# A change to a kernel

A Trainium2 kernel in raw Bass. Each change is traced through the code before it is run; then its result is given, and at the end why.

## The inputs

From the reference program:

~~~python
D_MODEL = 1024
BATCH = 1
SEQ = 512
DEPTH = 2
N_MIXERS = 2
RMS_EPS = 1e-6
LN_EPS = 1e-5
CHUNK = 128
A_WIDTH = 2 * D_MODEL
A_GROUPS = 8
A_GROUP_DIM = A_WIDTH // A_GROUPS
B_WIDTH = 3 * D_MODEL // 2
B_HEADS = 12
B_HEAD_DIM = B_WIDTH // B_HEADS
CONV_WIDTH = 4
RG_C = 8.0
N_A_LAYERS = (DEPTH + 1) // 2
N_B_LAYERS = DEPTH // 2
DEPTH_2 = 1
N_MEM = 256
EPS = 1e-6
FOX_HEADS = 8
FOX_HEAD_DIM = 64
FOX_WIDTH = FOX_HEADS * FOX_HEAD_DIM
Q_BLOCK = 128
GDN_HEADS = 4
GDN_HEAD_DIM = 128
GDN_WIDTH = GDN_HEADS * GDN_HEAD_DIM
CHUNK_2 = 64
MIX_WIDTH = FOX_WIDTH + GDN_WIDTH
IN_PROJ_SIZES = (FOX_WIDTH, FOX_WIDTH, FOX_WIDTH, FOX_HEADS,
                 GDN_WIDTH, GDN_WIDTH, GDN_WIDTH, GDN_WIDTH, GDN_HEADS, GDN_HEADS)
IN_PROJ_WIDTH = sum(IN_PROJ_SIZES)
SPLIT_POINTS = tuple(np.cumsum(IN_PROJ_SIZES)[:-1].tolist())
MEM_HEADS = 4
MEM_HEAD_DIM = D_MODEL // MEM_HEADS
D_FF = 2816
FFN_RESIDUAL_WEIGHT = 0.5
_drawn_inputs = setup_inputs
def setup_inputs(seed=0):
    out = dict(first_inputs(seed))
    for name, value in second_inputs(seed + 1).items():
        if name != "x":
            out[name + "_2"] = value
    return out
def setup_inputs(seed=0):
    import zlib
    import numpy as np
    out = dict(_drawn_inputs(seed))
    spreads = {}
    factors = {'a_ln_w': 3.056,
     'a_ln_b': 7.842,
     'b_gate_a_b': 8.0,
     'b_gate_x_b': 8.0,
     'ffn1_pre_norm_2': 3.209,
     'ffn1_post_norm_2': 4.552,
     'gdn_out_norm_2': 5.106,
     'mix_post_norm_2': 4.205,
     'mem_pre_norm_2': 4.91,
     'mem_kv_norm_2': 3.409,
     'mem_post_norm_2': 17.773,
     'ffn2_pre_norm_2': 87.209,
     'ffn2_post_norm_2': 158.943}
    for name, (base, spread) in spreads.items():
        noise = np.random.default_rng([zlib.crc32(name.encode()), seed]).standard_normal(out[name].shape)
        drawn = base * np.exp(spread * noise) if base else spread * noise
        out[name] = __import__('jax').numpy.asarray(drawn.astype(out[name].dtype))
    for name, factor in factors.items():
        out[name] = (out[name] * factor).astype(out[name].dtype)
    return out
~~~

## The kernel

This version passes the check below. Parts that the changes do not touch are left out, as marked.

~~~python
from contextlib import ExitStack
import numpy as np
import concourse.bass as bass
from concourse import mybir
F32 = mybir.dt.float32
F32R = mybir.dt.float32r
I32 = mybir.dt.int32
ALU = mybir.AluOpType
ACT = mybir.ActivationFunctionType
AX = mybir.AxisListType
P = 128
SEQ = 512
TOK = SEQ // P
D = 1024
KD = D // P
# ... lines 16 to 35 left out
VEC_SIZES = (
# ... lines 37 to 39 left out
    ("gconv", 4 * 3 * GH), ("out_norm", 1), ("mem_pre", KD), ("mem_kv", KD), ("mem_post", KD),
    ("ffn2_pre", KD), ("ffn2_post", KD), ("small_bias", 1), ("a_log", 1),
# ... lines 42 to 55 left out
PHASES = [
# ... lines 57 to 61 left out
    Phase("ffn2_up", 22, 16), Phase("ffn2_down", 8, 22),
# ... lines 63 to 66 left out
    for ph in phases:
        ph.base = base
        base += ph.rounds
        assert ph.rounds % 2 == 0
def rounds(eng, ph, body, step=None, last_apart=False):
    before = step.n if step else 0
    for parity in range(2):
        body(parity, parity, 0)
    if ph.rounds > 2:
        per_pair = step.n - before if step else 0
        if ph.rounds // 2 - last_apart > 1:
            with eng.Fori(1, ph.rounds // 2 - last_apart) as pair:
                if per_pair:
                    step.at = pair * per_pair + before
                for parity in range(2):
                    body(pair * 2 + parity, parity, pair)
        if step:
            assert step.n == before + 2 * per_pair, "a pair's steps differ from the peeled pair's"
            step.at = step.n = before + per_pair * (ph.rounds // 2)
        if last_apart:
            for parity in range(2):
                body(ph.rounds - 2 + parity, parity, ph.rounds // 2 - 1)
def wait_alone(eng, sem, value, passed):
    eng.wait_ge(sem, value)
    if not isinstance(value, int):
        eng.sem_inc(passed, 1)
def _members(kind, *parts):
    return [(f"{name}_{kind}", n) for name, n in parts]
STATS = ("s0", 1), ("s1", 1), ("s2", 1), ("s2b", 1), ("m", 1), ("f1", 1), ("s3", 1), ("mx", 1), ("s4", 1), ("mo", 1), ("s5", 1), ("f2", 1)
SPLITS = ("s0", KD), ("s1", KD), ("s2", KD), ("m", KD), ("s3", KD), ("m2", KD), ("s4", KD), ("s5", KD)
SQUARES = ("s0", KD), ("s1", KD), ("s2", 2 * KD), ("m", KD), ("s3", KD), ("s4", KD), ("s5", KD)
# ... lines 98 to 104 stand in the diff
    *(_members(kind, *FFNS) for kind in ("tg", "tu", "y", "yh", "yl")),
    _members("sg", *FFNS[1:]), _members("neg", ("lam", 1), ("rows", 1)), _members("exp", ("lam", 1), ("rows", 1)),
    *(_members(kind, ("gl", 2 * GH), ("go", GH)) for kind in ("sq", "sums", "diags", "spread", "scaled")),
    *([(f"b_{b}", n * KB), (f"g_{g}", n * 3 * GH)] for b, g, n in (("xb", "xb", 1), ("xc0", "c0", 1), ("taps", "taps", 2), ("xc", "conv", 1))),
    *(_members(kind, ("fx", FOXH * TOK), ("ma", MH * TOK)) for kind in ("s", "nm", "e", "p", "t", "pt")),
    [("causal", 2), ("masks", 26)], [("b_thg", KB), ("g_th", 4 * GH)], [("b_sg", KB), ("fx_r", FOXH * TOK)],
    [("raw_first0", 16), ("mem_in", 32)], [("raw_first1", 16), ("stored", 16 * KD)],
    [("fx_o", FOXH), ("ma_o", 2 * MH)], [("fx_hi", FOXH // 2), ("ma_hi", 2 * MH)], [("fx_lo", FOXH // 2), ("ma_lo", 2 * MH)],
]
class Sems:
    def __init__(self, nc, ctx):
        self.nc, self.ctx, self.made, self.key, self.start = nc, ctx, {}, {}, {}
        for members in SHARED:
            total = 0
            for name, n in members:
                self.key[name], self.start[name] = members[0][0], total
                total += n
    def __call__(self, name):
        key = self.key.get(name, name)
        if key not in self.made:
            self.made[key] = self.ctx.enter_context(self.nc.semaphore(key))
        return self.made[key]
    def due(self, name, value):
        return self(name), value + self.start.get(name, 0)
class Chain:
    def __init__(self, eng, sem):
        self.eng, self.sem, self.at, self.n = eng, sem, 0, 0
    def __call__(self, instruction):
        instruction.then_inc(self.sem, 1)
        self.at = self.at + 1
        self.n += 1
        self.eng.wait_ge(self.sem, self.at)
def first(r):
    return isinstance(r, int) and r == 0
def build(nc, dram, out, phases=PHASES, dump=None):
# ... lines 140 to 142 left out
    with ctx:
# ... lines 144 to 149 left out
        F = place("branch_out", 32, [KD, SEQ])
        YAT = 48
# ... lines 152 to 155 left out
        RB = place("rms_rows", 202, [SEQ])
# ... lines 157 to 164 left out
        PS = [ctx.enter_context(nc.psum_tensor(f"bank{i}", [P, SEQ], F32))[:, :] for i in range(8)]
        S = Sems(nc, ctx)
# ... lines 167 to 186 left out
        Y_H = place("ffn_y_hi", YAT, [KF, SEQ], F32R)
        Y_L = place("ffn_y_lo", YAT + 44, [KF, SEQ], F32R)
        def sp_loads(sp):
            for ph in phases:
                src = dram[ph.name]
                def body(r, parity, pair, ph=ph, src=src):
                    if isinstance(r, int) and ph.base + r == 0:
                        at = 0
                        for j, n in enumerate(ph.units):
                            sp.dma_start(RAW[:, 0, at:at + n, :].rearrange("p t n -> p (t n)"), src[0][:, at * P:(at + n) * P]).then_inc(S(f"raw_first{j}"), 16)
                            at += n
                        return
                    if not (isinstance(r, int) and ph.base + r < 2):
                        sp.wait_ge(units_ready, 4 * (ph.base - 1) + 4 * r)
                    sp.dma_start(RAW[:, parity, 0:ph.tiles, :].rearrange("p t n -> p (t n)"), src[r]).then_inc(S(f"raw{parity}"), 16)
                rounds(sp, ph, body)
        def split_unit(pool, ph, r, j, parity):
            n, at = ph.units[j], sum(ph.units[:j])
            hi, lo = WH[:, SLOT[j]:SLOT[j] + n, :], WL[:, SLOT[j]:SLOT[j] + n, :]
            raw = RAW[:, parity, at:at + n, :]
            if not (isinstance(r, int) and ph.base + r == 0):
                wait(pool, units_used, 4 * (ph.base - 1) + j + 1 + 4 * r)
            nc.gpsimd.tensor_scalar(hi, raw, 1.0, 0.0, ALU.mult, ALU.add).then_inc(S("units_hi"), 1)
            pool.wait_ge(*due("units_hi", 4 * ph.base + j + 1 + 4 * r))
            nc.gpsimd.tensor_tensor(lo, raw, hi.bitcast(F32), ALU.subtract).then_inc(units_ready, 1)
        def loaded(pool, ph, parity, pair):
            pool.wait_ge(*due(f"raw{parity}", pair * 16 + (8 * ph.base + 16 * parity)))
        def pool_split(pool):
            for ph in phases:
                if ph.name == "gdn_qkv":
# ... lines 217 to 223 stand in the diff
                    pool_causal_mask(pool)
                elif ph.name == "mix_out":
# ... lines 226 to 234 stand in the diff
                    for j in range(4):
# ... lines 236 to 243 stand in the diff
            for j in js:
                pe.wait_ge(units_ready, ph.used(r, j))
                for t in range(ph.units[j]):
                    if ready:
                        ready(k)
                    wh, wl = WH[:, SLOT[j] + t, :], WL[:, SLOT[j] + t, :]
                    nc.tensor.matmul(ps, wh, xh[:, k, :], start=k == 0, stop=False)
                    nc.tensor.matmul(ps, wl, xh[:, k, :], start=False, stop=False)
                    last = nc.tensor.matmul(ps, wh, xl[:, k, :], start=False, stop=k == last_k)
                    k += 1
                last.then_inc(units_used, 1)
        def tile_pair(pe, ph, banks, xh, xl, ready):
            for k in range(KD):
                ready(k)
                for i in range(2):
                    j, t = 2 * i + k // 4, k % 4
                    if t == 0:
                        pe.wait_ge(units_ready, ph.used(0, j))
                    wh, wl = WH[:, SLOT[j] + t, :], WL[:, SLOT[j] + t, :]
                    nc.tensor.matmul(banks[i], wh, xh[:, k, :], start=k == 0, stop=False)
                    nc.tensor.matmul(banks[i], wl, xh[:, k, :], start=False, stop=False)
                    last = nc.tensor.matmul(banks[i], wh, xl[:, k, :], start=False, stop=k == KD - 1)
                    if j == 0 and t == 3:
                        last.then_inc(units_used, 1)
            last.then_inc(units_used, 3)
        def token_tiles(pe, ph, r, parity, banks, xh, xl, ready=None, free=None):
            for j in range(4):
                k = 4 * parity + j
                pe.wait_ge(units_ready, ph.used(r, j))
                if ready:
# ... lines 274 to 292 left out
        def pe_spread(pe, name, diag, ps, n=SEQ):
            pe.wait_ge(*due(f"{name}_diag", 1))
            nc.tensor.matmul(ps[:, 0:n], ONES[:, :], diag, start=True, stop=True).then_inc(S(f"{name}_rows"), 1)
# ... lines 296 to 307 left out
        def dve_column(dve, step, name, ps, width, eps, n=TOK, col=None):
# ... lines 309 to 314 left out
        def dve_diag(dve, step, name, diag, n=TOK, at=0):
            col = bank_cols(n, at)
            nc.vector.tensor_tensor(
                diag.rearrange("p (a b) -> p a b", b=P),
                IDENT[:, :].unsqueeze(1).to_broadcast([P, n, P]),
                col.unsqueeze(2).to_broadcast([P, n, P]), ALU.mult).then_inc(S(f"{name}_diag"), 1)
        def act_split(act, name, k, parity, src, gain, ready, sq_scales=(None,)):
# ... lines 322 to 329 left out
        def dve_split(dve, name, k, parity, src, gain, accs):
# ... lines 331 to 333 left out
            for q, acc in enumerate(accs):
# ... lines 335 to 337 left out
                if first(k):
# ... lines 339 to 344 left out
        def act_rows(act, name, ps, dst, n=SEQ):
            wait(act, *due(f"{name}_rows", 1))
            nc.scalar.activation(dst, ps[:, 0:n], ACT.Copy).then_inc(S(f"{name}_rb"), 1)
# ... lines 348 to 379 left out
        def pe_a_v(pe):
            def body(r, parity, pair):
                def ready(k):
                    if isinstance(r, int) and r < 2:
                        pe.wait_ge(*due("s0_lo", k + 1))
                def free(i):
                    if not isinstance(r, int):
                        pe.wait_ge(*due("a_v_free", pair * 4 + (i - 3)))
                token_tiles(pe, PV, r, parity, PS[0:4], XH, XL, ready, free)
                if first(r):
                    pe.wait_ge(*due("ones", 1))
                    pe_sum(pe, "s0", ACC, PS[7])
                elif isinstance(r, int):
                    pe_spread(pe, "s0", DIAG, PS[6])
            rounds(pe, PV, body)
        def act_a_v(act):
            def body(r, parity, pair):
                if parity:
                    if isinstance(r, int):
                        wait(act, *due("s0_diag", 1))
                    wait(act, units_used, PV.used(r, 3))
                    for i in range(TOK):
                        nc.scalar.activation(A_V[:, i, bass.ds(pair * SEQ, SEQ)], PS[i], ACT.Gelu_apprx_tanh, scale=COL[:, i:i + 1]).then_inc(S("a_v_free"), 1)
                    if isinstance(r, int):
                        act_rows(act, "s0", PS[6], RB[:, :])
# ... lines 405 to 407 left out
            def body(r, parity, pair):
                if parity:
                    for i in range(TOK):
                        dve.wait_ge(*due("a_v_free", pair * 4 + (i + 1)))
                        step(nc.vector.bn_stats(BN[:, i, pair, :], A_V[:, i, bass.ds(pair * SEQ, SEQ)]))
# ... lines 413 to 418 left out
        def pe_a_ug(pe):
# ... lines 420 to 424 left out
            def body(r, parity, pair):
                for i, read in enumerate(("a_tu", "a_tg")):
                    bank_free(pe, read, r)
                    feature_tile(pe, PU, r, (2 * i, 2 * i + 1), PS[2 * parity + i], XH, XL)
                pe.wait_ge(*due("a_vn", r + 1))
                if not (isinstance(r, int) and r < 2):
                    pe.wait_ge(*due("a_s_read", r - 1))
                elif first(r):
                    pe.wait_ge(*due("ws_sums_copied", 2))
                for n in range(TOK):
                    last = nc.tensor.matmul(PS[4 + parity][:, n * P:(n + 1) * P], A_VN[:, parity, n, :], A_WS[:, pair, :], start=True, stop=True)
                last.then_inc(S("a_spatial"), 1)
# ... lines 437 to 441 left out
            def body(r, parity, pair):
                wait(act, *due("a_tu", r + 1))
                nc.scalar.activation(T[:, 3, :], T[:, 0, :], ACT.Gelu_apprx_tanh).then_inc(S("a_gu"), 1)
                wait(act, *due("a_tg", r + 1))
                nc.scalar.activation(T[:, 4, :], T[:, 1, :], ACT.Tanh, scale=0.5).then_inc(S("a_th"), 1)
                wait(act, *due("a_y", r + 1))
                nc.scalar.activation(A_YH[:, r, :], T[:, 5, :], ACT.Copy).then_inc(S("a_yh"), 1)
            rounds(act, PU, body)
        def dve_a_ug(dve, step):
# ... lines 451 to 453 left out
            def body(r, parity, pair):
# ... lines 455 to 460 left out
                nc.vector.tensor_tensor(T[:, 0, :], PS[2 * parity], RB[:, :], ALU.mult).then_inc(S("a_tu"), 1)
                dve.wait_ge(units_used, PU.used(r, 3))
                nc.vector.tensor_tensor(T[:, 1, :], PS[2 * parity + 1], RB[:, :], ALU.mult).then_inc(S("a_tg"), 1)
# ... lines 464 to 478 left out
        def pe_a_out(pe):
            pe.wait_ge(*due("a_tg", PU.rounds))
            def body(r, parity, pair):
                bank_free(pe, "a_x", r)
                feature_tile(pe, PO, r, range(4), PS[parity], A_YH, A_YL,
                             (lambda k: pe.wait_ge(*due("a_yl", k + 1))) if first(r) else None)
# ... lines 485 to 492 left out
            def body(r, parity, pair):
                dve.wait_ge(units_used, PO.used(r, 3))
                nc.vector.tensor_tensor(X[:, r, :], PS[parity], X[:, r, :], ALU.add).then_inc(S("a_x"), 1)
                dve_split(dve, "s1", r, parity, X[:, r, :], vec("norm1", r), [(PS[5], ACC)])
# ... lines 497 to 501 left out
        def log1p_exp_neg_abs(dve, step, name, out_, x, e, s2):
# ... lines 503 to 505 left out
            step(nc.vector.tensor_scalar(s2, e, 2.0, None, ALU.add))
            step(nc.vector.reciprocal(s2, s2))
            step(nc.vector.tensor_tensor(e, e, s2, ALU.mult))
            step(nc.vector.tensor_tensor(s2, e, e, ALU.mult))
            step(nc.vector.tensor_scalar(out_, s2, 1.0 / 17, None, ALU.mult))
            for n in (15, 13, 11, 9, 7, 5, 3):
                step(nc.vector.scalar_tensor_tensor(out=out_, in0=out_, scalar=1.0 / n, in1=s2, op0=ALU.add, op1=ALU.mult))
# ... lines 513 to 534 left out
        def pe_b_in(pe):
# ... lines 536 to 542 left out
            def body(r, parity, pair):
                if first(r):
                    pe.wait_ge(*due("a_x", PO.rounds))
                    tile_pair(pe, PB, PS[0:2], XH, XL, lambda k: pe.wait_ge(*due("s1_lo", k + 1)))
                    pe_sum(pe, "s1", ACC, PS[7])
                    return
                bank_free(pe, "b_xb", r)
                feature_tile(pe, PB, r, (0, 1), PS[2 * parity], XH, XL)
                second = isinstance(r, int) and r == 1
                if second:
                    pe_spread(pe, "s1", DIAG, PS[6])
                else:
                    gates(r - 1, 1 - parity)
                bank_free(pe, "b_tg", r)
                feature_tile(pe, PB, r, (2, 3), PS[2 * parity + 1], XH, XL)
                if second:
                    gates(0, 0)
# ... lines 560 to 563 left out
        def act_b_in(act):
            def gate_activations(r, parity):
                wait(act, *due("b_gates", 2 * r + 1))
                if not first(r):
# ... lines 568 to 581 left out
            def side_and_root(r, parity):
                wait(act, *due("b_tg", r + 1))
                if not first(r):
# ... lines 585 to 587 left out
                if not first(r):
                    wait(act, *due("b_scan", r))
                nc.scalar.activation(SQ_, A2_, ACT.Sqrt).then_inc(S("b_mult"), 1)
            def body(r, parity, pair):
                if first(r):
                    wait(act, *due("gates_in", 16))
                    act_rows(act, "s1", PS[6], RB[:, :])
                wait(act, *due("b_xb", r + 1))
                nc.scalar.activation(B_XC[:, parity, :], B_XB[:, parity, XB0:XB0 + SEQ], ACT.Identity,
                                     scale=V_[:, bass.ds(VEC["conv"] + 3 * KB + r, 1)], bias=V_[:, bass.ds(VEC["conv_b"] + r, 1)]).then_inc(S("b_xc0"), 1)
                if not (isinstance(r, int) and r < 2):
                    wait(act, *due("b_gates", 2 * r - 2))
                nc.scalar.activation(B_ST[:, parity, :, :], B_GW[:, r, :, :], ACT.Copy).then_inc(S("b_stage"), 1)
                if not first(r):
                    gate_activations(r - 1, 1 - parity)
                    if not (isinstance(r, int) and r == 1):
                        round_y(r - 2)
                    side_and_root(r - 1, 1 - parity)
# ... lines 606 to 611 left out
        def dve_b_in(dve, step):
            dve_column(dve, step, "s1", PS[7][:, 0:4], D, RMS_EPS)
            dve_diag(dve, step, "s1", DIAG)
            def side(r, parity):
                dve.wait_ge(units_used, PB.used(r, 3))
                nc.vector.tensor_tensor(B_TG[:, parity, :], PS[2 * parity + 1], RB[:, :], ALU.mult).then_inc(S("b_tg"), 1)
# ... lines 618 to 628 left out
            def scan(r, parity):
                if not first(r):
# ... lines 631 to 648 left out
            def side_gate(r, parity):
                if not first(r):
# ... lines 651 to 653 left out
            def body(r, parity, pair):
                if first(r):
                    dve.wait_ge(*due("s1_rb", 1))
                dve.wait_ge(units_used, PB.used(r, 1))
                nc.vector.tensor_tensor(B_XB[:, parity, XB0:XB0 + SEQ], PS[2 * parity], RB[:, :], ALU.mult).then_inc(S("b_xb"), 1)
                second = isinstance(r, int) and r == 1
                if not first(r):
                    side(r - 1, 1 - parity)
                    if not second:
                        scan(r - 2, parity)
                conv(r, parity)
                if not first(r):
                    input_term(r - 1, 1 - parity)
                    if not second:
                        low_y(r - 2)
                    root_term(r - 1)
                    side_gate(r - 1, 1 - parity)
# ... lines 671 to 681 left out
        def pe_b_out(pe):
# ... lines 683 to 691 left out
            def body(r, parity, pair):
                if first(r):
# ... lines 694 to 699 left out
                elif isinstance(r, int) and r == 1:
# ... lines 701 to 710 left out
        def act_b_out(act):
            rounds(act, PBO, lambda r, parity, pair: act_split(
                act, "s2", r, parity, X[:, r, :], NG[:, bass.ds(r, 1)], lambda: wait(act, *due("b_x", r + 1)),
                (None, vec("normf", r))))
        def dve_b_out(dve, step):
            def body(r, parity, pair):
                dve.wait_ge(units_used, PBO.used(r, 3))
                nc.vector.tensor_tensor(X[:, r, :], PS[parity], X[:, r, :], ALU.add).then_inc(S("b_x"), 1)
                dve.wait_ge(*due("b_x", r + 1))
                dve_split(dve, "s2", r, parity, X[:, r, :], NG[:, bass.ds(r, 1)], [(PS[4], ACC), (PS[5], ACC2)])
            rounds(dve, PBO, body, last_apart=True)
        def pe_ffn_up(pe, f, stat, before_bank, after_sum):
            ph = PH[f"{f}_up"]
            def body(r, parity, pair):
                if first(r):
                    pe.wait_ge(*due(before_bank[0], before_bank[1]))
                    tile_pair(pe, ph, PS[0:2], XH, XL, lambda k: pe.wait_ge(*due(f"{stat}_lo", k + 1)))
                    after_sum(0)
                    return
                for i, read in enumerate((f"{f}_tg", f"{f}_tu")):
                    bank_free(pe, read, r)
                    feature_tile(pe, ph, r, (2 * i, 2 * i + 1), PS[2 * parity + i], XH, XL)
                    if isinstance(r, int) and r == 1 and i == 0:
                        after_sum(1)
# ... lines 735 to 737 left out
            def body(r, parity, pair):
                wait(act, *due(f"{f}_tg", r + 1))
                nc.scalar.activation(T[:, 2, :], T[:, 0, :], ACT.Silu).then_inc(S(f"{f}_sg"), 1)
                wait(act, *due(f"{f}_y", r + 1))
                nc.scalar.activation(Y_H[:, r, :], T[:, 3, :], ACT.Copy).then_inc(S(f"{f}_yh"), 1)
            rounds(act, ph, body)
        def dve_ffn_up(dve, step, f):
            ph = PH[f"{f}_up"]
            def body(r, parity, pair):
                dve.wait_ge(units_used, ph.used(r, 1))
                nc.vector.tensor_tensor(T[:, 0, :], PS[2 * parity], RB[:, :], ALU.mult).then_inc(S(f"{f}_tg"), 1)
                dve.wait_ge(units_used, ph.used(r, 3))
                nc.vector.tensor_tensor(T[:, 1, :], PS[2 * parity + 1], RB[:, :], ALU.mult).then_inc(S(f"{f}_tu"), 1)
                dve.wait_ge(*due(f"{f}_tu", r + 1))
                dve.wait_ge(*due(f"{f}_sg", r + 1))
                nc.vector.tensor_tensor(T[:, 3, :], T[:, 1, :], T[:, 2, :], ALU.mult).then_inc(S(f"{f}_y"), 1)
                dve.wait_ge(*due(f"{f}_yh", r + 1))
                nc.vector.tensor_tensor(Y_L[:, r, :], T[:, 3, :], Y_H[:, r, :].bitcast(F32), ALU.subtract).then_inc(S(f"{f}_yl"), 1)
            rounds(dve, ph, body)
        def act_branch_tile(act, n, k, parity, src, to=F):
# ... lines 758 to 761 left out
        SUM_BANK = {"f1": 6, "mx": 6, "mo": 5, "f2": 5}
        def dve_branch_tile(dve, n, k, parity):
            bank = PS[SUM_BANK[n]]
            dve.wait_ge(*due(f"{n}_sq", k + 1))
            if first(k):
# ... lines 767 to 771 left out
        def pe_ffn_down(pe, f, n, after=None):
            ph = PH[f"{f}_down"]
            def body(r, parity, pair):
                if first(r):
                    pe.wait_ge(*due(f"{f}_tu", PH[f"{f}_up"].rounds))
                bank_free(pe, f"{n}_sq", r)
                feature_tile(pe, ph, r, range(4), PS[parity], Y_H, Y_L,
                             (lambda k: pe.wait_ge(*due(f"{f}_yl", k + 1))) if first(r) else None)
                if after and isinstance(r, int):
                    after(r)
            rounds(pe, ph, body)
        def act_ffn_down(act, f, n, after=None):
            ph = PH[f"{f}_down"]
            def body(r, parity, pair):
                wait(act, units_used, ph.used(r, 3))
                act_branch_tile(act, n, r, parity, PS[parity])
                if after and isinstance(r, int):
                    after(r)
            rounds(act, ph, body)
        def dve_ffn_down(dve, step, f, n, after=None):
            def body(r, parity, pair):
                dve_branch_tile(dve, n, r, parity)
                if after and isinstance(r, int) and r < 2:
                    after(r)
            rounds(dve, PH[f"{f}_down"], body, last_apart=True)
            dve_column(dve, step, n, PS[7][:, 0:4], D, RMS_EPS)
            dve_diag(dve, step, n, DIAG)
        def dve_residual(dve, step, n, k, gain, weight, f, pooled=False):
            t = PS[7]
            step(nc.vector.scalar_tensor_tensor(out=t, in0=f[:, k, :], scalar=vec(gain, k), in1=PS[6], op0=ALU.mult, op1=ALU.mult))
            nc.vector.scalar_tensor_tensor(out=X[:, k, :], in0=t, scalar=weight, in1=X[:, k, :], op0=ALU.mult, op1=ALU.add).then_inc(S(f"{n}_x"), 1)
            dve.wait_ge(*x_ready(n, k, pooled))
        POOL_TILES = (2, 4, 7)
        def pool_residuals(pool, n, gain, weight, f):
            for k in POOL_TILES:
                pool.wait_ge(*due(f"{n}_f", k + 1))
                nc.gpsimd.tensor_scalar(f[:, k, :], f[:, k, :], vec(gain, k), weight, ALU.mult, ALU.mult).then_inc(S("pool_scaled"), 1)
            pool.wait_ge(*due(f"{n}_rb", 1))
            pool.wait_ge(*due("pool_scaled", base_of[n] + len(POOL_TILES)))
            for i, k in enumerate(POOL_TILES):
# ... lines 812 to 818 stand in the diff
            if k in POOL_TILES:
                return due("pool_x", base_of[n] // 2 + POOL_TILES.index(k) + 1)
            return due(f"{n}_x", k + 1 - sum(q < k for q in POOL_TILES))
        def dve_join(dve, step, n, gain, weight, nxt, next_gain, bank, f=F, pooled=False):
            dve.wait_ge(*due(f"{n}_rb" if pooled else f"{n}_rows", 1))
            for k in range(KD + 1):
                if k < KD and not (pooled and k in POOL_TILES):
                    dve_residual(dve, step, n, k, gain, weight, f, pooled)
                if k >= 1:
                    dve.wait_ge(*x_ready(n, k - 1, pooled))
                    dve_split(dve, nxt, k - 1, (k - 1) % 2, X[:, k - 1, :], vec(next_gain, k - 1), [(bank, ACC)])
        def act_join(act, n, nxt, next_gain, before=None, pooled=False):
            for k in range(KD):
                if before:
                    before(k)
                act_split(act, nxt, k, k % 2, X[:, k, :], vec(next_gain, k), lambda: wait(act, *x_ready(n, k, pooled)))
        C2, CF = bank_cols(TOK), bank_cols(TOK, 1)
        def pe_between(pe, i):
            if i == 0:
                pe.wait_ge(*due("s2_added", 2 * KD))
                for q, acc in enumerate((ACC, ACC2)):
                    for t in range(TOK):
                        last = nc.tensor.matmul(PS[7][:, 4 * q + t:4 * q + t + 1], acc[:, t * P:(t + 1) * P], ONES[:, 0:1], start=True, stop=True)
                last.then_inc(S("s2_sum"), 1)
            else:
                pe_spread(pe, "s2", T[:, 0, :], PS[6])
                pe_spread(pe, "s2b", T[:, 1, :], PS[5])
        def dve_between(dve, step):
            dve_column(dve, step, "s2", PS[7][:, 0:4], D, RMS_EPS, col=SM[:, 4:8])
            x, x_bank = SM[:, 20:24], PS[7][:, 96:100]
# ... lines 849 to 853 left out
            dve_diag(dve, step, "s2", T[:, 0, :])
            dve_diag(dve, step, "s2b", T[:, 1, :], at=1)
# ... lines 856 to 860 left out
        def act_between(act):
            act_rows(act, "s2b", PS[5], RB[:, :])
# ... lines 863 to 891 left out
        def act_mem_norm(act, r):
            if r == 1:
                act_rows(act, "m", PS[4], MROW, n=MEM)
# ... lines 895 to 910 left out
        def pe_mem_keys(pe):
            def body(r, parity, pair):
                if first(r):
                    pe.wait_ge(*due("m_lo", KD))
                for i in range(2):
                    if not (isinstance(r, int) and r < 2):
                        pe.wait_ge(*due("mk", r * 2 + (i - 3)))
                    feature_tile(pe, PMK, r, (2 * i, 2 * i + 1), key_bank(2 * parity + i), MK_HI, MK_LO)
                if first(r):
                    pe_sum(pe, "f1", ACC, PS[7])
                elif isinstance(r, int) and r == 1:
                    pe_spread(pe, "f1", DIAG, PS[6])
# ... lines 923 to 926 left out
        def act_mem_keys(act):
# ... lines 928 to 934 left out
            act_join(act, "f1", "s3", "mix_pre", before)
# ... lines 936 to 976 left out
        def pe_mix_in(pe):
            def fox_v(r, parity, pair):
                if first(r):
# ... lines 980 to 982 left out
                if first(r):
# ... lines 984 to 995 left out
            def fox_qk(r, parity, pair):
                if first(r):
                    pe.wait_ge(*due("rows_x", 1))
                elif isinstance(r, int) and r == 1:
# ... lines 1000 to 1026 left out
        def dve_mix_read(dve, t):
            ph, r, i = mix_tile(t)
            dve.wait_ge(units_used, ph.used(r, 2 * i + 1))
            if t < NCONV:
                if t >= 2:
                    dve.wait_ge(*due("g_conv", t - 1))
                nc.vector.tensor_tensor(G_XB[t % 2][:, 8:8 + SEQ], PS[5 + t % 2], RB[:, :], ALU.mult).then_inc(S("g_xb"), 1)
            else:
                if t >= NCONV + 2:
                    dve.wait_ge(*due("g_zs", t - NCONV - 1))
                nc.vector.tensor_tensor(T[:, 4 + t % 2, :], PS[5 + t % 2], RB[:, :], ALU.mult).then_inc(S("g_z"), 1)
# ... lines 1038 to 1062 left out
        def act_mix_in(act):
# ... lines 1064 to 1067 left out
            act_rows(act, "s3", PS[6], RB[:, :])
# ... lines 1069 to 1071 left out
            act_exp_neg(act, "rows", T[:, 4, :])
            act.wait_ge(*due("cols_t", 1))
            nc.scalar.activation(COLS[:, :, 0:100], PS[5].rearrange("p (t c) -> p t c", t=TOK)[:, :, 0:100], ACT.Copy).then_inc(S("cols"), 1)
        def pe_cols(pe):
            pe.wait_ge(*due("rows", 1))
# ... lines 1077 to 1079 left out
        def dve_mix_in(dve, step):
# ... lines 1081 to 1085 left out
            step(nc.vector.tensor_tensor(X_, PS[1], RB[:, :], ALU.mult))
# ... lines 1087 to 1091 left out
            log1p_exp_neg_abs(dve, step, "rows", LP, X_, E_, S2_)
# ... lines 1093 to 1104 left out
            nc.vector.tensor_tensor(R_[e, :].rearrange("p (n c) -> p n c", c=CH), chunks[:, :, CH - 1:CH].to_broadcast([GH, SEQ // CH, CH]), chunks, ALU.subtract).then_inc(S("rows"), 1)
            def fox_qk(r, parity, pair):
                dve.wait_ge(units_used, PFQ.used(r, 1))
                nc.vector.scalar_tensor_tensor(out=FQ[:, r, :], in0=PS[2 * parity], scalar=FOXD ** -0.5, in1=RB[:, :], op0=ALU.mult, op1=ALU.mult).then_inc(S("fq"), 1)
                dve.wait_ge(units_used, PFQ.used(r, 3))
                nc.vector.tensor_tensor(FK[:, r, :], PS[2 * parity + 1], RB[:, :], ALU.mult).then_inc(S("fk"), 1)
# ... lines 1111 to 1115 left out
        def pe_fox(pe):
            pe.wait_ge(*due("fk", PFQ.rounds))
            for i in range(STEPS + 5):
                h, qt = divmod(i, TOK)
                if i < STEPS:
# ... lines 1121 to 1124 left out
                    n, rows = (qt + 1) * P, slice(64 * (h % 2), 64 * (h % 2) + 64)
                    if i >= 2:
                        pe.wait_ge(*due("fx_sv", i - 1))
                    nc.tensor.matmul(PS[i % 2][:, 0:n], FQ[rows, h // 2, qt * P:(qt + 1) * P], FK[rows, h // 2, 0:n], start=True, stop=True).then_inc(S("fx_s"), 1)
# ... lines 1129 to 1149 left out
        def dve_fox(dve, step):
# ... lines 1151 to 1153 left out
            for i in range(STEPS + 1):
# ... lines 1155 to 1175 left out
                elif i % 2 == 0 and 1 <= t <= NCONV:
# ... lines 1177 to 1199 left out
        def act_fox(act):
            MXC, SUMC = SC[:, 0:32], SC[:, 32:64]
            for i in range(STEPS + 3):
# ... lines 1203 to 1217 left out
                elif i % 2 and 0 <= t < NTILES:
# ... lines 1219 to 1282 left out
        def pe_gdn_products(pe):
            pe.wait_ge(*due("fx_e", STEPS))
            pe_norms(pe, "gl", "gl_sq", 8, 32)
            for h in range(GH):
                if h >= 2:
                    pe.wait_ge(*due("g_er", h - 1))
                elif h == 0:
# ... lines 1290 to 1400 left out
        def pe_levels(pe):
            for n, b in enumerate(LEVELS):
                for p in range(TOK):
# ... lines 1404 to 1407 left out
                    elif m >= 2:
# ... lines 1409 to 1594 left out
        F2 = place("branch_out_2", YAT, [KD, SEQ])
# ... lines 1596 to 1602 left out
        def pe_branch(pe, ph, n, ready=None):
            def body(r, parity, pair):
                for i in range(2):
                    if not (isinstance(r, int) and r < 2):
                        pe.wait_ge(*due(f"{n}_sq", r * 2 + (i - 3)))
                    feature_tile(pe, ph, r, (2 * i, 2 * i + 1), PS[2 * parity + i], XH, XL, ready if first(r) and i == 0 else None)
            rounds(pe, ph, body)
        def act_branch(act, ph, n, to):
            def body(r, parity, pair):
                for i in range(2):
                    wait(act, units_used, ph.used(r, 2 * i + 1))
                    if not (isinstance(r, int) and r == 0):
                        wait(act, *due(f"{n}_added", r * 2 + (i - 1)))
                    nc.scalar.activation(to[:, r * 2 + i, :], PS[2 * parity + i], ACT.Copy).then_inc(S(f"{n}_f"), 1)
                    nc.scalar.activation(T[:, i, :], PS[2 * parity + i], ACT.Square).then_inc(S(f"{n}_sq"), 1)
            rounds(act, ph, body)
        def dve_branch(dve, ph, n):
            def body(r, parity, pair):
                for i in range(2):
                    bank = PS[SUM_BANK[n]]
                    dve.wait_ge(*due(f"{n}_sq", r * 2 + (i + 1)))
                    if first(r) and i == 0:
                        nc.vector.tensor_copy(bank, T[:, i, :]).then_inc(S(f"{n}_added"), 1)
                    else:
                        dve.wait_ge(*due(f"{n}_added", r * 2 + i))
                        to = ACC if isinstance(r, int) and r == ph.rounds - 1 and i == 1 else bank
                        nc.vector.tensor_tensor(to, bank, T[:, i, :], ALU.add).then_inc(S(f"{n}_added"), 1)
# ... lines 1630 to 1641 left out
        def pe_mem_kv(pe):
            def values(r, parity, pair):
                if first(r):
# ... lines 1645 to 1649 left out
                if first(r):
                    pe_sum(pe, "mx", ACC, PS[7])
                elif isinstance(r, int) and r == 1:
                    pe_spread(pe, "mx", DIAG, PS[6])
            rounds(pe, PMV, values)
            def queries(r, parity, pair):
                if first(r):
# ... lines 1657 to 1667 left out
        def act_mem_kv(act):
# ... lines 1669 to 1673 left out
            act_join(act, "mx", "s4", "mem_pre", lambda k: values(1) if k == 4 else None)
            act_rows(act, "s4", PS[6], RB[:, :])
        def dve_mem_kv(dve, step):
            dve_column(dve, step, "mx", PS[7][:, 0:4], D, RMS_EPS)
            dve_diag(dve, step, "mx", DIAG)
            dve_join(dve, step, "mx", "mix_post", 1.0, "s4", "mem_pre", PS[3], f=F2)
# ... lines 1680 to 1682 left out
            def queries(r, parity, pair):
                for i in range(2):
                    dve.wait_ge(units_used, PMQ.used(r, 2 * i + 1))
                    nc.vector.scalar_tensor_tensor(out=MQ[:, r * 2 + i, :], in0=PS[2 * parity + i], scalar=MHD ** -0.5, in1=RB[:, :], op0=ALU.mult, op1=ALU.mult).then_inc(S("mq"), 1)
# ... lines 1687 to 1763 left out
        full = reached("ffn2_down")
        @block.sync
        def _(sp):
            sp_loads(sp)
            last = {"a_out": "a_x", "b_out": "b_x", "ffn1_down": "f1_x", "mix_out": "mx_x", "mem_o": "mo_x", "ffn2_down": "f2_x"}[end]
            for k in range(KD):
                sp.wait_ge(*(x_ready("f2", k, True) if full else due(last, k + 1)))
# ... lines 1771 to 1773 left out
        def _(pool):
            pool_setup(pool)
            pool_split(pool)
            if full:
                pool_residuals(pool, "f2", "ffn2_post", 0.5, F)
        @block.tensor
        def _(pe):
# ... lines 1781 to 1786 left out
            if reached("ffn1_down"):
                pe_ffn_up(pe, "ffn1", "s2", ("b_x", KD), lambda i: pe_between(pe, i))
                pe_ffn_down(pe, "ffn1", "f1", lambda r: pe_mem_norm(pe, r))
                pe_mem_keys(pe)
            if reached("mix_out"):
# ... lines 1792 to 1797 left out
                pe_branch(pe, PMO, "mx", lambda k: pe.wait_ge(*due("mx_lo", max(k - 3, 1))))
            if reached("mem_o"):
                pe_mem_kv(pe)
                pe_mem_attention(pe)
                pe_branch(pe, PMEMO, "mo", lambda k: pe.wait_ge(*due("ma_lo", k + 1)))
                pe_sum(pe, "mo", ACC, PS[7])
                pe_spread(pe, "mo", DIAG, PS[6])
            if reached("ffn2_down"):
                def between(i):
                    if i == 0:
                        pe_sum(pe, "s5", ACC, PS[7])
                    else:
                        pe_spread(pe, "s5", DIAG, PS[6])
                pe_ffn_up(pe, "ffn2", "s5", ("mo_sq", KD), between)
                pe_ffn_down(pe, "ffn2", "f2")
                pe_sum(pe, "f2", ACC, PS[7])
                pe_spread(pe, "f2", DIAG, PS[6])
        @block.scalar
        def _(act):
            act_setup(act)
            act_lru_cols(act)
            act_a_v(act)
            act_a_ug(act)
            act_a_out(act)
            if reached("b_out"):
                act_b_loads(act)
                act_b_in(act)
                act_b_out(act)
            if reached("ffn1_down"):
                act_between(act)
                act_ffn_up(act, "ffn1")
                act_mem_squares(act)
                act_ffn_down(act, "ffn1", "f1", lambda r: act_mem_norm(act, r))
                act_mem_keys(act)
            if reached("mix_out"):
                act_mix_in(act)
                act_fox(act)
                act_gdn_products(act)
                act_levels(act)
                act_chunks(act)
                act_mem_prepare(act)
                act_branch(act, PMO, "mx", F2)
            if reached("mem_o"):
# ... lines 1841 to 1848 stand in the diff
                act_ffn_down(act, "ffn2", "f2")
                act_rows(act, "f2", PS[6], RB[:, :])
        @block.vector
        def _(dve):
            step = Chain(dve, S("vector_steps"))
            dve_setup(dve, step)
            dve_lru_cols(dve, step)
            dve_a_v(dve, step)
            dve_a_ug(dve, step)
            dve_a_out(dve, step)
            if reached("b_out"):
                dve_b_in(dve, step)
                dve_b_out(dve, step)
            if reached("ffn1_down"):
                dve_between(dve, step)
                dve_ffn_up(dve, step, "ffn1")
                dve_mem_squares(dve)
                dve_ffn_down(dve, step, "ffn1", "f1", lambda r: dve_mem_norm(dve, step, r))
                dve_join(dve, step, "f1", "ffn1_post", 0.5, "s3", "mix_pre", PS[0])
            if reached("mix_out"):
                dve_mix_in(dve, step)
                dve_fox(dve, step)
                dve_gdn_products(dve, step)
                dve_levels(dve, step)
                dve_chunks(dve, step)
                dve_mem_prepare(dve)
                dve_branch(dve, PMO, "mx")
            if reached("mem_o"):
                dve_mem_kv(dve, step)
                dve_mem_attention(dve, step)
# ... lines 1879 to 1885 stand in the diff
                dve.wait_ge(*due("s5_rb", 1))
                dve_ffn_up(dve, step, "ffn2")
                dve_ffn_down(dve, step, "ffn2", "f2")
                dve.wait_ge(*due("f2_rb", 1))
                for k in range(KD):
                    if k not in POOL_TILES:
                        dve_residual(dve, step, "f2", k, "ffn2_post", 0.5, F, True)
    return nc
def _cols(w, m):
    k = w.shape[0] // P
    return w[:, m * P:(m + 1) * P].reshape(k, P, P).transpose(1, 0, 2)
def _tiles(w, order):
    return np.stack([np.concatenate([_cols(w, a), _cols(w, b)], 1).reshape(P, -1) for a, b in order])
def _singles(w):
    return np.stack([_cols(w, m).reshape(P, -1) for m in range(w.shape[1] // P)])
def _moving(w):
    n = w.shape[1] // 512
    return w.reshape(2, 4, P, n, 512).transpose(3, 0, 2, 1, 4).reshape(2 * n, P, 4 * 512)
def _vec(v):
    return v.reshape(-1, P).T
def layout(i):
    a = {}
    a["x"] = i["x"][0].T.reshape(KD, P, SEQ).transpose(1, 0, 2)
    w = i["a_w_in"][0]
    a["a_v"] = _moving(w[:, AW:2 * AW])
    a["a_ug"] = _tiles(w, [(m, 2 * KA + m) for m in range(KA)])
    a["a_out"] = _singles(i["a_w_out"][0])
    a["a_w_s"] = i["a_w_s"][0].transpose(2, 0, 1)
    a["a_b_s"] = i["a_b_s"][0].reshape(-1)
    w = i["b_w_in"][0]
    a["b_in"] = _tiles(w, [(m, KB + m) for m in range(KB)])
# ... lines 1917 to 1943 left out
    vecs = {
# ... lines 1945 to 1950 left out
        "mem_pre": i["mem_pre_norm_2"][0], "mem_kv": i["mem_kv_norm_2"][0], "mem_post": i["mem_post_norm_2"][0],
        "ffn2_pre": i["ffn2_pre_norm_2"][0], "ffn2_post": i["ffn2_post_norm_2"][0],
# ... lines 1953 to 1966 left out
~~~

## The check

Each version is built for the chip and then run in the instruction-level simulator with its race detector on. The run must end, and the outputs must be finite and agree with the reference within bounds. A version can fail by a data race, a semaphore race, a deadlock, NaN or inf, wrong values, a read of memory that it has not written, or a refusal by the build. The simulator fills memory that was never written with NaN and refuses most reads of bytes that still belong to an earlier tile. The race detector takes semaphore waits and drains, with what follows from them, as order. Queue order serves between TensorE's matmuls and transposes, except in the row-tile case below; on another engine it does not order a compute instruction's write after an earlier compute instruction's read, whatever the distance. It also counts as data races, when nothing orders them, two engines on one PSUM bank and 32-partition quadrant, reads included; two matmuls from different row tiles of one tiling mode into one bank and quadrant; and two Pool instructions in which different Q7 cores both read or both write the same 16 partitions, the cores being counted from each operand's start partition. A wait on an engine's compute instruction covers its earlier compute instructions. Most reads of SBUF or PSUM bytes last written under another tensor's name are refused, padding included.

## Change 1, to the kernel above

~~~diff
--- before.py
+++ after.py
@@ -98,7 +98,7 @@
 BRANCHES = ("f1", KD), ("mx", KD), ("mo", KD), ("f2", KD)
 FFNS = ("a", KA), ("ffn1", KF), ("ffn2", KF)
 SHARED = [
-    _members("sum", *(s for s in STATS if s[0] != "s2b")), _members("diag", *STATS), _members("rows", *STATS), _members("rb", *(s for s in STATS if s[0] not in ("s2", "f1", "mx"))),
+    _members("sum", *(s for s in STATS if s[0] != "s2b")), _members("diag", *STATS), _members("rows", *STATS), _members("rb", *(s for s in STATS if s[0] not in ("s2", "f1", "mx", "mo"))),
     _members("hi", *SPLITS), _members("lo", *SPLITS), _members("sq", *SQUARES), _members("added", *SQUARES),
     *(_members(kind, *BRANCHES) for kind in ("f", "sq", "added")),
     _members("x", ("f1", KD), ("mx", KD), ("mo", KD - 3), ("f2", KD - 3)),
@@ -217,7 +217,6 @@
                     pool_fox(pool)
                 if ph.name in ("gdn_qkv", "gdn_z"):
                     continue
-                after_first = None
                 if ph.name == "a_ug":
                     pool_causal_w_s(pool)
                 elif ph.name == "fox_qk":
@@ -226,9 +225,7 @@
                     pool_fox_lo(pool)
                     pool_levels(pool)
                     pool_gates(pool)
-                elif ph.name == "ffn2_up":
-                    after_first = lambda: pool_residuals(pool, "mo", "mem_post", 1.0, F2)
-                def body(r, parity, pair, ph=ph, after_first=after_first):
+                def body(r, parity, pair, ph=ph):
                     very_first = isinstance(r, int) and ph.base + r == 0
                     if not very_first:
                         loaded(pool, ph, parity, pair)
@@ -236,8 +233,6 @@
                         if very_first:
                             pool.wait_ge(*due(f"raw_first{j}", 16))
                         split_unit(pool, ph, r, j, parity)
-                    if first(r) and after_first:
-                        after_first()
                 rounds(pool, ph, body)
         def feature_tile(pe, ph, r, js, ps, xh, xl, ready=None):
             k, last_k = 0, sum(ph.units[j] for j in js) - 1
@@ -812,7 +807,7 @@
                 nc.gpsimd.tensor_tensor(f[:, k, :], f[:, k, :], RB[:, :], ALU.mult).then_inc(S("pool_scaled"), 1)
                 pool.wait_ge(*due("pool_scaled", base_of[n] + len(POOL_TILES) + i + 1))
                 nc.gpsimd.tensor_tensor(X[:, k, :], f[:, k, :], X[:, k, :], ALU.add).then_inc(S("pool_x"), 1)
-        base_of = {"mo": 0, "f2": 2 * len(POOL_TILES)}
+        base_of = {"f2": 0}
         def x_ready(n, k, pooled):
             if not pooled:
                 return due(f"{n}_x", k + 1)
@@ -1841,8 +1836,7 @@
                 act_mem_kv(act)
                 act_mem_attention(act)
                 act_branch(act, PMEMO, "mo", F2)
-                act_rows(act, "mo", PS[6], RB[:, :])
-                act_join(act, "mo", "s5", "ffn2_pre", pooled=full)
+                act_join(act, "mo", "s5", "ffn2_pre")
             if reached("ffn2_down"):
                 act_rows(act, "s5", PS[6], RB[:, :])
                 act_ffn_up(act, "ffn2")
@@ -1879,7 +1873,7 @@
                 dve_branch(dve, PMEMO, "mo")
                 dve_column(dve, step, "mo", PS[7][:, 0:4], D, RMS_EPS)
                 dve_diag(dve, step, "mo", DIAG)
-                dve_join(dve, step, "mo", "mem_post", 1.0, "s5", "ffn2_pre", PS[4], f=F2, pooled=full)
+                dve_join(dve, step, "mo", "mem_post", 1.0, "s5", "ffn2_pre", PS[4], f=F2)
             if reached("ffn2_down"):
                 dve_column(dve, step, "s5", PS[7][:, 0:4], D, RMS_EPS)
                 dve_diag(dve, step, "s5", DIAG)
~~~

### Trace

1. Hunks in order.
 - SHARED: the `rb` row drops `mo`. The following context line, `_members("x", ("f1", KD), ("mx", KD), ("mo", KD - 3), ("f2", KD - 3))`, is unchanged.
 - `pool_split`, three hunks: the `after_first` hook is removed, and with it `pool_residuals(pool, "mo", ...)`, which touched F2, RB, X, `pool_scaled` and `pool_x`.
 - `base_of` becomes `{"f2": 0}`.
 - Scalar engine: `act_rows(act, "mo", PS[6], RB[:, :])` is removed and the `mo` join loses `pooled=full`.
 - Vector engine: the `mo` `dve_join` loses `pooled=full`. It therefore reads PS[6], PS[7], F2 and X for all eight tiles.

2. The `rb` counts. Could dropping `mo` leave later members at a wrong start? The list becomes s0, s1, s2b, m, s3, s4, s5, f2. The only `mo_rb` increment was in the removed `act_rows`, and the only wait on it was `due(f"{n}_rb" if pooled else f"{n}_rows", 1)`, which now picks `mo_rows`. The start of `s5_rb` falls by 1 and so does the number of increments before it. The two agree.

3. The pool semaphores. Formerly `mo` raised `pool_scaled` 6 times (3 scalings and 3 multiplies) and `pool_x` 3 times. With `mo` gone, f2 starts from zero. `base_of["f2"] = 0` gives waits of `0 + 3`, then 4, 5, 6 on `pool_scaled`, and `0 // 2 + index + 1` = 1, 2, 3 on `pool_x`. These match the three increments per stage. `base_of[n]` is not looked up with "mo", because the non-pooled arm of `x_ready` returns first.

4. The new reads by the vector engine in the `mo` join. The first line per tile is `scalar_tensor_tensor(out=t, in0=f[:, k, :], ..., in1=PS[6], ...)`, with one PSUM tensor input, F2 being in SBUF. The second takes `in0=t` (PS[7]) and X from SBUF, again one PSUM input. This respects the Trainium skill's PSUM page, which allows a VectorE instruction at most one. PS[6] is written by `pe_spread(pe, "mo", DIAG, PS[6])`, whose matmul increments `mo_rows`; the join waits for it.

5. Does anyone else touch PS[6] or PS[7] during the join? The scalar read of PS[6] for `mo` is gone. PE's next work is `pe_ffn_up` for ffn2: `tile_pair` uses PS[0:2], then `between(0)` runs the s5 sum in PS[7], and `between(1)` the s5 spread in PS[6]. The spread waits on `s5_diag`, which the vector engine issues only after the join and `dve_column`. The wait inside `pe_sum` is in left-out lines. Within the tile loop, a non-pooled k waits for `mo_x` k+1 after the X write, so the next write of PS[7] follows that wait.

6. The `x` semaphore. The starts from SHARED are f1 = 0, mx = 8, mo = 16, f2 = 16 + 5 = 21. `dve_residual` issues `.then_inc(S(f"{n}_x"), 1)` once per tile. The loop condition is `k < KD and not (pooled and k in POOL_TILES)`; with `pooled=False` it holds for k = 0 to 7. So `mo` makes 8 increments, not 5, and the semaphore stands at 24 when the `mo` join ends.
 For `mo` itself, `x_ready` gives 16 + k + 1, that is 17 to 24, which is correct for both the scalar and the vector join.

7. What does that do to f2? The waits come from `due(f"{n}_x", k + 1 - sum(q < k for q in POOL_TILES))`:
 - k = 0: 21 + 1 = 22
 - k = 1: 23
 - k = 3: 24
 - k = 5: 25
 - k = 6: 26
 The real f2 increments carry the semaphore to 25, 26, 27, 28 and 29. So the waits for k = 0, 1 and 3 are met by `mo` increments 22, 23 and 24, and those for k = 5 and 6 by the f2 writes of tiles 0 and 1.

8. Who relies on these waits? First the sync engine: after `sp_loads`, `sp.wait_ge(*(x_ready("f2", k, True) if full else ...))` runs for each k. The last load of ffn2_down (r = 7) waits only for `units_ready` of 4 * (base - 1) + 28, so it is issued while ffn2_down is still running. The k = 0 wait for 22 is then already met, since ffn2 could not have begun without the `mo` join. The lines that follow the wait are left out, but the wait is there to guard the output of X tile k. A transfer of X[:, 0, :] behind it is not ordered with the f2 write `out=X[:, k, :]`, and no printed vector wait names that transfer.

9. Is there a fault visible wholly in printed lines? In the f2 loop, `dve_residual(dve, step, "f2", 0, ...)` does this: write PS[7] (with a step wait), read PS[7] and write X[0] with the increment to 25, then wait for 22. That wait passes at once on the value 24. The next call, k = 1, at once writes `out=t` = PS[7] while the read of PS[7] by the tile 0 X update has no wait behind it. The step wait covers only the first instruction of tile 0, issued before that read. The check says vector queue order does not order a write after an earlier read. The same occurs between k = 1 and k = 3 (wait 23) and between k = 3 and k = 5 (wait 24). Nothing else stands between the calls: `k in POOL_TILES` only skips tiles. This is a data race on every schedule.

10. Could it be a semaphore race instead? Every printed increment of this shared semaphore comes from the vector engine, in the queue order of one stream, so each threshold is met by one definite increment, merely the wrong one. Could it hang? Every f2 threshold is at most 26, below the final 29, so no wait starves. Wrong output in tiles 0 and 1 could follow from an early transfer, but the unordered accesses come with it.

11. Weighing. The removed pool work, the `rb` count, `base_of` and the `mo` operands are consistent. The leftover `("mo", KD - 3)` shifts f2's start by 3 too little, so the f2 waits pass early. Certain consequences are the unordered PS[7] rewrite in the f2 loop and, ahead of it in time, the output guard on X passing before the final residual. The forecast is a data race, with wrong values as the second symptom.

Verdict before the run: it fails with a data race (chance of passing: 3 in 100).

### Result

The version failed with a data race.

~~~text
RaceCondition: Single-core race (core 0)
WRITE(residual_49) without proper synchronization with prior op READ(residual_49) that updates raw_first1 to 32, but this WRITE only waited on raw_first1 >= 16. The prior op is SDMA packets on HWDGE queue of SP (qSPDynamicHW) engines 0,1,2,3,4,5,6,7,8,9,10,11,12,13,14,15 (#151 on engine 0).
Prior Instruction I-582 :  SP DMACopy wait:S[f1_x]>=22 out=[dt.float32@out_set:[[4096, 128], [1, 512]]] in=[dt.float32@residual_49_set:[[4096, 128], [1, 512]]] queue=qSPDynamicHW mode=Copy oob_is_err=True cce_op=AluOpType.bypass single_packet=False ant_dge_precooked=True  update:S[raw_first1]+=16
Current Instruction I-12653 : DVE TensorScalarPtr wait:S[vector_steps]>=432 out=[dt.float32@residual_49_set:[[4096, 128], [1, 512]]] in=[dt.float32@bank7_set:[[512, 128], [1, 512]], 0.5, dt.float32@residual_49_set:[[4096, 128], [1, 512]]] op0=AluOpType.mult reverse0=False op1=AluOpType.add reverse1=False apply_transpose=False is_tensor_scalar_addr=False is_scalar_tensor_tensor=True is_tensor_tensor_scan=False negate_second_output=False  update:S[f1_x]++1
~~~

## Trying a fix

Steps 6 to 8 found this fault: `f1_x` is the shared `x` semaphore, and I-582 waits for 22, which the `mo` join already supplies, so it reads `residual_49` before I-12653 writes it. The member `("mo", KD - 3)` must count the eight increments now made, `KD`.

~~~diff
--- before.py
+++ after.py
@@ -102,5 +102,5 @@
     _members("hi", *SPLITS), _members("lo", *SPLITS), _members("sq", *SQUARES), _members("added", *SQUARES),
     *(_members(kind, *BRANCHES) for kind in ("f", "sq", "added")),
-    _members("x", ("f1", KD), ("mx", KD), ("mo", KD - 3), ("f2", KD - 3)),
+    _members("x", ("f1", KD), ("mx", KD), ("mo", KD), ("f2", KD - 3)),
     *(_members(kind, *FFNS) for kind in ("tg", "tu", "y", "yh", "yl")),
     _members("sg", *FFNS[1:]), _members("neg", ("lam", 1), ("rows", 1)), _members("exp", ("lam", 1), ("rows", 1)),
~~~

The start of `f2` becomes 24, so its waits are 25 to 29, each met by the f2 write of its own tile. That orders both the output transfers and the rewrites of PS[7]. No increment or instruction is added. The remaining risk is a second fault in the non-pooled `mo` join, such as a missing order on PS[6], PS[7] or RB, which depends partly on left-out lines; the printed waits appear to cover these. Chance of passing: 88 in 100.

The patched version passed the check.

The run confirms the resized `mo` member; the patched version was not run on a chip. The patch cures the fault: each f2 wait again names its own tile's increment. It adds no instruction and gives up no part of the change. The reported race on tile 0 is gone, and the rewrites of PS[7] are ordered by the same line, though neither was tested alone. The printed lines show no other place to mend.

## Why change 1 failed

The deciding rule is in the code: the size in `SHARED` of a member that others follow must equal the increments made under its name, because `Sems` adds up the sizes to place the starts of the later members. Before the change the pooled `mo` join made exactly 5, which `KD - 3` reserved.

A chip would be harmed too (not run): output copies may leave before the final residual is added, giving stale output, since, by the Trainium skill's page "Trainium Architecture — The Big Picture", the engines synchronize only through semaphores.

The trace in hindsight. The forecast was right, and steps 6 to 8 decided it. Step 2 was wrong that `due(f"{n}_rb" if pooled else f"{n}_rows", 1)` held the only wait on `mo_rb`: `pool_residuals(pool, "mo", ...)` also waited on it with `due(f"{n}_rb", 1)`. The change removes that call, so the conclusion of step 2 on the `rb` counts stands. Step 8 left the copy's own lines open; the message settles them. Step 9's rewrite of PS[7] is not the reported pair and was not run alone. It also holds between tiles 5 and 6 (wait 25). The patched version lacks it, because its wait after tile 0 is 25. Step 10 names tiles 0 and 1 for wrong output, but the waits for tiles 3, 5 and 6 do not cover those tiles' own updates either. Step 5 left the wait inside `pe_sum` unseen, and the patched version gives no sign of trouble there.

To carry over. When a change alters how many increments one member of a shared, offset semaphore makes, recount that member's reserved size and recompute every later member's waits against the real running total.
